# A change to a kernel

A Trainium2 kernel in raw Bass. Each change is traced through the code before it is run; then its result is given, and at the end why.

## The inputs

From the reference program:

~~~python
D_MODEL = 1024
BATCH = 1
SEQ = 1024
DEPTH = 1
ATT_HEADS = 8
ATT_HEAD_DIM = 64
ATT_WIDTH = ATT_HEADS * ATT_HEAD_DIM
Q_BLOCK = 128
FORGET_BIAS_CENTER = 2.0
GM_GROUPS = 4
GM_GROUP_DIM = 128
GM_WIDTH = GM_GROUPS * GM_GROUP_DIM
GM_CHUNK = 128
PEER_HEADS = 8
PEER_KEY_DIM = 256
PEER_HALF = PEER_KEY_DIM // 2
N_KEYS = 128
N_EXPERTS = N_KEYS * N_KEYS
PEER_TOPK = 16
PEER_TOK_BLOCK = 128
IN_COLS = 3 * ATT_WIDTH + ATT_HEADS + 2 * GM_WIDTH + 2 * D_MODEL
SPLIT_POINTS = (ATT_WIDTH, 2 * ATT_WIDTH, 3 * ATT_WIDTH, 3 * ATT_WIDTH + ATT_HEADS,
                3 * ATT_WIDTH + ATT_HEADS + 2 * GM_WIDTH,
                3 * ATT_WIDTH + ATT_HEADS + 2 * GM_WIDTH + D_MODEL)
EPS = 1e-6
kernel_name = "fox_gmlp_peer_adaln_hybrid"
_drawn_inputs = setup_inputs
def setup_inputs(seed: int = 0) -> dict:
    key = jax.random.key(seed)
    ks = jax.random.split(key, 20)
    nrm = jax.random.normal
    L, D = DEPTH, D_MODEL
    return {
        "x": nrm(ks[0], (BATCH, SEQ, D), jnp.float32),
        "c": nrm(ks[1], (BATCH, D), jnp.float32),
        "w_mod": nrm(ks[2], (L, D, 6 * D), jnp.float32) * (0.5 * D ** -0.5),
        "b_mod": nrm(ks[3], (L, 6 * D), jnp.float32) * 0.02,
        "norm1_g": 1.0 + 0.05 * nrm(ks[4], (L, D), jnp.float32),
        "w_in": nrm(ks[5], (L, D, IN_COLS), jnp.float32) * D ** -0.5,
        "b_forget": FORGET_BIAS_CENTER + 0.5 * nrm(ks[6], (L, ATT_HEADS), jnp.float32),
        "ln_v_g": 1.0 + 0.05 * nrm(ks[7], (L, GM_WIDTH), jnp.float32),
        "w_spatial": nrm(ks[8], (L, GM_GROUPS, GM_CHUNK, GM_CHUNK), jnp.float32) * GM_CHUNK ** -0.5,
        "b_spatial": 1.0 + 0.1 * nrm(ks[9], (L, GM_GROUPS, GM_CHUNK), jnp.float32),
        "w_branch_a": nrm(ks[10], (L, ATT_WIDTH, D), jnp.float32) * ATT_WIDTH ** -0.5,
        "w_branch_b": nrm(ks[11], (L, GM_WIDTH, D), jnp.float32) * GM_WIDTH ** -0.5,
        "w_out": nrm(ks[12], (L, D, D), jnp.float32) * D ** -0.5,
        "norm2_g": 1.0 + 0.05 * nrm(ks[13], (L, D), jnp.float32),
        "w_query": nrm(ks[14], (L, D, PEER_HEADS * PEER_KEY_DIM), jnp.float32) * D ** -0.5,
        "sub_keys": nrm(ks[15], (L, PEER_HEADS, 2, N_KEYS, PEER_HALF), jnp.float32) * PEER_HALF ** -0.5,
        "expert_u": nrm(ks[16], (L, N_EXPERTS, D), jnp.float32) * D ** -0.5,
        "expert_v": nrm(ks[17], (L, N_EXPERTS, D), jnp.float32) * PEER_HEADS ** -0.5,
        "final_g": 1.0 + 0.05 * nrm(ks[18], (D,), jnp.float32),
    }
def setup_inputs(seed=0):
    import zlib
    import numpy as np
    out = dict(_drawn_inputs(seed))
    spreads = {}
    factors = {'b_mod': 3.358,
     'norm1_g': 4.522,
     'b_forget': 2.716,
     'ln_v_g': 8.0,
     'b_spatial': 4.318,
     'norm2_g': 14.066}
    for name, (base, spread) in spreads.items():
        noise = np.random.default_rng([zlib.crc32(name.encode()), seed]).standard_normal(out[name].shape)
        drawn = base * np.exp(spread * noise) if base else spread * noise
        out[name] = __import__('jax').numpy.asarray(drawn.astype(out[name].dtype))
    for name, factor in factors.items():
        out[name] = (out[name] * factor).astype(out[name].dtype)
    return out
~~~

## The kernel

This version passes the check below. Parts that the changes do not touch are left out, as marked.

~~~python
from contextlib import ExitStack
import concourse.bass as bass
from concourse import mybir
F32 = mybir.dt.float32
F32R = mybir.dt.float32r
BF16 = mybir.dt.bfloat16
F16 = mybir.dt.float16
U32 = mybir.dt.uint32
ALU = mybir.AluOpType
ACT = mybir.ActivationFunctionType
AX = mybir.AxisListType
P = 128
D = 1024
SEQ = 1024
KD = D // P
TT = SEQ // P
HALF = 512
NH, DH = 8, 64
AW = NH * DH
GG, GD = 4, 128
GW = GG * GD
PH, TOPK, NKEYS = 8, 16, 128
# ... lines 23 to 30 left out
GATHERED = 3
DENSE = SEQ - GATHERED * P
HD = DENSE // 2
# ... lines 34 to 37 left out
RETRIEVE = "retrieve"
# ... lines 39 to 45 left out
        self.bank = [self.psum[:, n, :] for n in range(8)]
    def sem(self, name, lasting=False):
        stack, sems = {False: (self.early, self.early_sems), RETRIEVE: (self.second, self.second_sems)}.get(lasting, (None, None))
        s = (stack or self.ctx).enter_context(self.nc.semaphore(name))
        if stack:
            sems.append(s)
        return s
# ... lines 53 to 68 left out
    def at(self, name, kb, shape, dt=F32):
        return self.nc.alloc_sbuf_tensor_at(name, shape, dt, offset=BASE + int(kb * KB))
# ... lines 71 to 80 left out
        self.hi = core.at(name + "_hi", kb_hi, shape, F32R)
        self.lo = core.at(name + "_lo", kb_lo, shape, F32R)
class Part:
    def __init__(self, halves, at):
        self.hi, self.lo = halves.hi[:, at], halves.lo[:, at]
# ... lines 86 to 88 left out
    def __init__(self, core, tag, raw, hi, lo, cw=CW, free=4, lasting=False):
# ... lines 90 to 97 left out
        self.loaded = core.sems(f"{tag}_loaded", 2, lasting)
        self.hi_done = core.sems(f"{tag}_hi_done", 2, lasting)
        self.lo_done = core.sems(f"{tag}_lo_done", 2, lasting)
        self.products = core.sem(f"{tag}_products", lasting)
        self.evicted = core.sem(f"{tag}_evicted", lasting)
    def load(self, sp, s, i, parts, ahead=False):
# ... lines 104 to 106 left out
        for k, src in parts:
# ... lines 108 to 121 left out
    def produced(self, unit):
        return unit + 1 + self.FREE + 1
    def channels_unit(self, nc, pe, bank, s, nb, x, half, unit, kbs=range(KD), xk=0):
# ... lines 125 to 156 left out
        self.ss_done, self.ms_done, self.root_done, self.rstd_done, self.turned, self.affine, self.halved = (
            core.sem(f"{tag}_{n}") for n in ("ss_done", "ms_done", "root_done", "rstd_done", "turned", "affine", "halved"))
# ... lines 159 to 166 left out
        at = slice(half * TT // 2, (half + 1) * TT // 2)
        nc.scalar.activation(self.root[:, at], self.ss[:, at], ACT.Sqrt).then_inc(self.root_done, 1)
    def invert(self, nc, dve, half):
        at = slice(half * TT // 2, (half + 1) * TT // 2)
# ... lines 171 to 188 left out
        self.nc, self.core, self.t, self.ring, self.w_query, self.sub_keys_t, self.h = nc, core, t, ring, w_query, sub_keys_t, h
# ... lines 190 to 212 left out
    U = 8
    NC = D // CW
    def __init__(self, nc, core, t, x, w_a, w_b, w_out, y, yb_hi, yb_lo, m, h2, x2_dram, begin):
        self.nc, self.core, self.t, self.begin = nc, core, t, begin
# ... lines 217 to 224 left out
        self.gate = [core.at(f"mg_gate{b}", 184 + 8 * b, [P, 2, SEQ]) for b in range(2)]
# ... lines 226 to 234 left out
        self.loaded, self.hi_done, self.lo_done = core.sems("mg_loaded", 2), core.sem("mg_hi_done"), core.sem("mg_lo_done")
        self.products, self.evicted = core.sem("mg_products"), core.sem("mg_evicted")
# ... lines 237 to 243 left out
        self.x2_done, self.squared, self.averaged, self.rooted, self.xn_done, self.turned, self.affine, self.halved = (
            core.sem(f"ro_{n}") for n in ("x2_done", "squared", "averaged", "rooted", "xn_done", "turned", "affine", "halved"))
# ... lines 246 to 270 left out
        at = self.out_columns(c) * CW
# ... lines 272 to 385 left out
        c, b, half, side = self.units[n]
        to, k = slice(half * HALF, (half + 1) * HALF), 2 * half
# ... lines 388 to 453 left out
        c, b, half, side = self.units[n]
# ... lines 455 to 464 left out
        ops = [(a[:, k0 + k, b * P:(b + 1) * P], v[k]) for a, v in ((w.lo, hi), (w.hi, lo), (w.hi, hi)) for k in range(4)]
# ... lines 466 to 482 left out
        def turn(tile):
            pe.wait_ge(self.xn_done, tile + 1)
            if tile >= 2:
                pe.wait_ge(self.affine, tile - 1)
            for k in range(KD):
                last = nc.tensor.transpose(self.core.bank[4 + 2 * (tile % 2) + k // 4][:, (k % 4) * P:(k % 4 + 1) * P],
                                           self.xn[tile % 2][:, k * P:(k + 1) * P], self.t.ident[:])
            last.then_inc(self.turned, 1)
# ... lines 491 to 524 left out
def front(nc, core, t, x, c_in, small, b_forget, norm, ring, ring_g, w_in, w_mod_first, w_mod_rest, w_spatial, b_spatial,
          h, u_t, gv, v, yb_hi, yb_lo, y, middle, retrieve_ahead):
    staged = [core.at(f"pj_staged{k}", 160 + 2 * k, [P, HALF]) for k in range(4)]
    WM = 3
# ... lines 529 to 540 left out
    FIRST = 4
# ... lines 542 to 549 left out
    stored, qk_hi = core.sems("pj_stored", 4, True), core.sem("pj_qk_hi")
    ws_in, bs_in, wm_in = core.sem("gm_ws_in"), core.sem("gm_bs_in"), core.sems("gm_wm_in", FIRST)
    turned, var_done, root_done, wt_done, vn_done, mixed, read = (
        core.sem(f"gm_{n}") for n in ("turned", "var_done", "root_done", "wt_done", "vn_done", "mixed", "read"))
# ... lines 554 to 587 left out
    AHEAD_GATES = 2
    def place(u):
        return u // TT, u // TT % 2, TT - 1 - u % TT
# ... lines 591 to 600 left out
        half = 1 - n // 4
# ... lines 602 to 605 left out
    with nc.Block() as block:
# ... lines 607 to 706 left out
        def _(dve):
# ... lines 708 to 762 left out
            def mod_tile(m):
                for b in (2 * m, 2 * m + 1):
# ... lines 765 to 767 left out
                    else:
                        src, row = wm[(b - FIRST) % WM], silu_rest
# ... lines 770 to 946 left out
        def _(pe):
# ... lines 948 to 950 left out
            def turn(n):
                k, half = norm_units[n]
                norm.scaled(pe, half)
                if n >= 3:
                    pe.wait_ge(norm.affine, n - 2)
                for tt in range(4):
                    last = nc.tensor.transpose(core.bank[4 + n % 3][:, tt * P:(tt + 1) * P],
                                               norm.xn[:, half * 4 + tt, k * P:(k + 1) * P], t.ident[:])
                last.then_inc(norm.turned, 1)
# ... lines 960 to 1012 left out
            def gate_ops(g):
                n, half = g // 2, g % 2
                ops = [(w[:, kb, :], hh[:, kb, half * HALF:(half + 1) * HALF])
                       for w, hh in passes(ring_g.halves[n % 2], h) for kb in range(KD)]
                return [(g, m, len(ops), lhsT, rhs) for m, (lhsT, rhs) in enumerate(ops)]
            def gate(pe, ops):
# ... lines 1019 to 1058 left out
            def weigh(m, r):
# ... lines 1060 to 1066 left out
                base = m % 2 * 2 * P
# ... lines 1068 to 1087 left out
            for m in range(PAIRS):
# ... lines 1089 to 1091 left out
                if m + AHEAD_GATES < 2 * GATE_SLOTS:
                    fill, ops = gate, gate_ops(m + AHEAD_GATES)
                else:
                    k = 2 * (m + AHEAD_GATES - 2 * GATE_SLOTS)
                    fill, ops = middle.merge, middle.merge_ops(k) + middle.merge_ops(k + 1)
# ... lines 1097 to 1118 left out
        def _(act):
# ... lines 1120 to 1134 left out
            def affine(n):
# ... lines 1136 to 1138 left out
                src = core.bank[4 + n % 3][:]
# ... lines 1140 to 1213 left out
            def evict_gate(r):
                act.wait_ge(ring_g.products, ring_g.produced(r))
                act.wait_ge(stored[r % 2], 16 * (QK_USES + r // 2))
# ... lines 1217 to 1230 left out
            def raise_v(hd):
                if hd == 0:
                    act.wait_ge(ring.lo_done[LAST % 2], LAST // 2 + 2)
                elif hd == 1:
                    act.wait_ge(v_split, 2)
                    for j in (2, 3):
                        act.wait_ge(stored[j], 16 * QK_USES)
# ... lines 1238 to 1293 left out
        def _(pool):
            nc.gpsimd.memset(t.ident[:], 0.0).then_inc(idsem, 1)
            nc.gpsimd.memset(t.mask[:], 0.0).then_inc(idsem, 1)
            nc.gpsimd.memset(t.tri[:], 1.0).then_inc(idsem, 1)
            nc.gpsimd.iota(t.iota16[:], pattern=[[1, TOPK]], base=0, channel_multiplier=0,
                           allow_small_or_imprecise_dtypes=True)
            pool.wait_ge(idsem, 3)
            nc.gpsimd.affine_select(out=t.ident[:], in_=t.ident[:], compare_op=ALU.not_equal, fill=1.0, base=0,
                                    pattern=[[-1, P]], channel_multiplier=1).then_inc(consts, 1)
            nc.gpsimd.affine_select(out=t.mask[:], in_=t.mask[:], compare_op=ALU.is_ge, fill=NEG, base=0,
                                    pattern=[[-1, P]], channel_multiplier=1).then_inc(consts, 1)
            nc.gpsimd.affine_select(out=t.tri[:], in_=t.tri[:], compare_op=ALU.is_ge, fill=0.0, base=0,
                                    pattern=[[1, P]], channel_multiplier=-1).then_inc(consts, 1)
            for use in range(2 * QK_USES):
                c, j = use // 4, use % 4
                rows_at = slice(c * CW + (j % 2) * P, c * CW + (j % 2 + 1) * P)
                pool.wait_ge(qk_hi, use + 1)
                pool.dma_start(t.qk_dram[0, rows_at, (j // 2) * HALF:(j // 2 + 1) * HALF], staged_r[use % 2][:].bitcast(F32)).then_inc(stored[use % 2], 16)
                pool.wait_ge(ring.evicted, first[QK + c] + j + 1 + ring.FREE)
                pool.dma_start(t.qk_dram[1, rows_at, (j // 2) * HALF:(j // 2 + 1) * HALF],
                               staged_r[2 + use % 2][:].bitcast(F32)).then_inc(stored[2 + use % 2], 16)
            for r in range(2 * GATE_SLOTS):
                pool.wait_ge(ring_g.evicted, r + 1 + ring_g.FREE)
                pool.dma_start(t.gate_dram[(r // 2) * P:(r // 2 + 1) * P, (r % 2) * HALF:(r % 2 + 1) * HALF],
# ... lines 1318 to 1327 stand in the diff
        self.u_columns = expert_u_t
        self.u_rows = expert_u[0].rearrange("(i j) d -> j i d", j=NKEYS)
        self.dram = core.dram("ahead_dram", [self.BLOCKS, P, 2, HD])
        self.un_in, self.stored = core.sems("ah_un_in", 2, True), core.sems("ah_stored", 2, True)
        self.turned, self.hi_out, self.left, self.lo_out, self.hidden, self.gelued = (
            core.sem(f"ah_{n}", True) for n in ("turned", "hi_out", "left", "lo_out", "hidden", "gelued"))
# ... lines 1334 to 1345 stand in the diff
        self.g = [at(f"ah_g_sc{m}", 197 + 1.25 * m, [P, HD]) for m in range(2)]
        self.ut_hi, self.ut_lo = ([hh[:, :, DENSE + m * P:DENSE + (m + 1) * P] for m in range(2)] for hh in (self.h.hi, self.h.lo))
        self.turn_bank, self.hide_bank = self.core.bank[0:2], self.core.bank[2:4]
    def ut(self, ut, m, q):
# ... lines 1350 to 1373 stand in the diff
    def lower_columns(self, eng, unit_of, n):
        m = self.place(n)
        eng.wait_ge(self.raised, n + 1)
        unit_of.tensor_tensor(self.ut_lo[m], self.un[m][:], self.ut_hi[m].bitcast(F32), ALU.subtract).then_inc(self.lowered, 1)
    def load(self, sp, n, m):
# ... lines 1379 to 1393 stand in the diff
                kb = 4 * q + k
                last = self.nc.tensor.matmul(self.turn_bank[q][:, k * P:(k + 1) * P], self.un[m][:, kb * P:(kb + 1) * P], self.t.ident[:],
                                             start=k == 0, stop=k == 3, is_transpose=True, skip_group_check=True)
            last.then_inc(self.turned, 1)
    def leave(self, pe, n, m):
        for q in range(2):
            pe.wait_ge(self.hi_out, (n - self.HEADS) * 2 + (q + 1))
            self.nc.tensor.matmul(self.turn_bank[q].rearrange("p (k n) -> p k n", k=4), self.t.minus[:], self.ut(self.ut_hi, m, q),
                                  start=False, stop=True, skip_group_check=True).then_inc(self.left, 1)
    def hide(self, pe, n, m, half):
        if n < self.HEADS:
            pe.wait_ge(self.lowered, n + 1)
# ... lines 1406 to 1416 stand in the diff
            act.wait_ge(self.turned, (n - self.HEADS) * 2 + (q + 5))
            act.wait_ge(self.hidden, n * 2 + 2)
            self.nc.scalar.activation(self.ut(self.ut_hi, m, q), self.turn_bank[q].rearrange("p (k n) -> p k n", k=4),
                                      ACT.Copy).then_inc(self.hi_out, 1)
    def lower(self, act, n, m):
        for q in range(2):
            act.wait_ge(self.left, (n - self.HEADS) * 2 + (q + 1))
            self.nc.scalar.activation(self.ut(self.ut_lo, m, q), self.turn_bank[q].rearrange("p (k n) -> p k n", k=4),
                                      ACT.Copy).then_inc(self.lo_out, 1)
    def gelu(self, act, n, half, first=False):
        act.wait_ge(self.hidden, n * 2 + (half + 5))
# ... lines 1428 to 1433 stand in the diff
    def prime_scalar(self, act):
        act.sem_inc(self.lo_out, 2)
        act.sem_inc(self.gelued, 2)
def retrieve(block, nc, core, t, ring, begin, w_query, h, pick_i, pick_j, gate, ahead):
# ... lines 1438 to 1443 left out
    hots = core.at("rt_hots", 64, [P, 2 * TT * TOPK, TOPK], BF16)[:]
    hot = [hots[:, p * TT * TOPK:(p + 1) * TT * TOPK, :] for p in range(2)]
# ... lines 1446 to 1453 stand in the diff
    lowest, spare = core.at("rt_lowest", 202.5, [P, TT]), core.at("rt_spare", 202.75, [P, 8])
    placed, apart, hot_done, picked = (core.sem(f"rt_{n}", lasting=RETRIEVE) for n in ("placed", "apart", "hot_done", "picked"))
# ... lines 1456 to 1462 left out
    settled = core.sem("rt_settled", lasting=RETRIEVE)
    U = 4
    JOBS, FIRST_JOB = ahead.IN_HEADS, ahead.FIRST
    @block.sync
    def _(sp):
# ... lines 1468 to 1474 left out
        query_weights(5)
        for n in range(ahead.HEADS):
# ... lines 1477 to 1500 stand in the diff
        ring.split_lo(nc.gpsimd, pool, 1, 0, U)
        def decode(h, s):
            pl, (a, b) = place[:].rearrange("p t k -> p (t k)"), (ab[s][:, 0, :], ab[s][:, 1, :])
# ... lines 1504 to 1521 left out
            pool.drain()
            nc.gpsimd.tensor_scalar(b, b, 0.0, None, ALU.max)
# ... lines 1524 to 1543 stand in the diff
                                        ALU.mult).then_inc(picked, 1)
        ring.split_lo(nc.gpsimd, pool, 0, 1, 2 * U)
# ... lines 1546 to 1554 stand in the diff
        def units(d, half, j):
            ring.channels_unit(nc, pe, core.bank[j % 2], d % 2, j % 2, h, half, d * U + j)
        def scores(h, half):
            if h in (0, begin.FIRST_KEYS // 2) and half == 0:
                pe.wait_ge(sk_in[0 if h == 0 else 1], 16)
            pe.wait_ge(q_copied, h * U + 2 * half + 2)
            for m in range(2 * half, 2 * half + 2):
                pe.wait_ge(sc_copied, 4 + h * U + m - 1)
# ... lines 1563 to 1567 left out
        for d in range(PH):
            n = d - FIRST_JOB
            job = 0 <= n < JOBS
# ... lines 1571 to 1579 left out
            if job:
                ahead.hide(pe, n, n % 2, 1)
            scores(d, 1)
# ... lines 1583 to 1589 stand in the diff
        def exponentials(h):
            act.wait_ge(ranked, h + 1)
            nc.scalar.activation(lowest[:], best[:, :, 0], ACT.Copy, scale=-1.0)
            act.drain()
            for tt in range(TT):
                ins = nc.scalar.activation(gate[:, tt, h * TOPK:(h + 1) * TOPK], best[:, tt, :], ACT.Exp,
                                           bias=lowest[:, tt:tt + 1], accum_out=esum[:, tt, h:h + 1])
            ins.then_inc(exped, 1)
        def apart_squared(h, p):
            act.wait_ge(apart, h * 2 + (p + 1))
            nc.scalar.activation(hot[p], hot[p], ACT.Square)
            act.drain()
        def one_hot_side(h, p):
            nc.scalar.activation(hot[p], hot[p], ACT.Relu, scale=-1.0, bias=1.0).then_inc(hot_done, 1)
# ... lines 1604 to 1607 left out
        def queries(d, j):
            act.wait_ge(ring.products, ring.produced(d * U + j))
# ... lines 1610 to 1612 left out
        def score(d, half):
            if d >= 2 and half == 0:
                act.wait_ge(searched, d - 1)
            for m in range(2 * half, 2 * half + 2):
                act.wait_ge(scored, d * U + m + 1)
                nc.scalar.activation(sc[d % 2][:, 2 * m:2 * m + 2, :, :].rearrange("p t q k -> p (t q k)"), core.bank[4 + m % 2],
                                     ACT.Copy).then_inc(sc_copied, 1)
        def chunk(d, exps=None):
            n = d - FIRST_JOB
            job = 0 <= n < JOBS
            if 0 < d < PH - 1:
                ring.split_hi(nc, act, (d + 1) % 2, (d + 1) // 2, d * U)
            queries(d, 0)
# ... lines 1626 to 1643 stand in the diff
        chunk(1)
# ... lines 1645 to 1671 stand in the diff
            for r in range(len(values)):
                nc.vector.max(top[r][:, 0:8], values[r])
# ... lines 1674 to 1763 left out
        def normalise():
            dve.wait_ge(exped, PH)
# ... lines 1766 to 1781 left out
        dve.drain().then_inc(settled, 1)
        normalise()
        dve.drain().then_inc(settled, 1)
    return settled
class Scatter:
    G = 16
    def __init__(self, nc, core, t, ahead):
        self.nc, self.core, self.t, self.ahead = nc, core, t, ahead
        G, B = self.G, t.WB
        self.NG, self.GROUPS, self.TILES = B // G, DENSE // G, DENSE // B
        self.JOBS = ahead.BLOCKS - ahead.HEADS
# ... lines 1793 to 1799 stand in the diff
            for k, n in enumerate(("hj", "hi", "hg", "hl")))
        self.hot_g = [hot_g0, hot_g1]
        self.w = [core.at(f"sc_w{s}", 64 - 64 * s, [P, NKEYS, B]) for s in range(2)]
# ... lines 1803 to 1844 stand in the diff
            for g in range(GATHERED):
                nc.scalar.activation(g_gate[:, :, g], gate[:, TT - GATHERED + g, :], ACT.Copy)
        @block.vector
        def _(dve):
            for g in range(GATHERED):
                tile = TT - GATHERED + g
                last = nc.vector.scalar_tensor_tensor(out=g_row[:, :, g], in0=pick_i[:, tile, :], scalar=float(NKEYS),
# ... lines 1852 to 1859 stand in the diff
    def vector(self, dve, then):
        nc = self.nc
        keys = self.iota[:].unsqueeze(1).to_broadcast([P, self.G // 2, NKEYS, 2])
        for g in range(self.GROUPS):
            s = g % 2
# ... lines 1865 to 1871 stand in the diff
                dve.wait_ge(self.laid, 2)
            nc.vector.tensor_tensor(self.hot_i[s][:], keys, self.pairs(self.it, g), ALU.is_equal)
            if g == 0:
                dve.wait_ge(self.rounded, 1)
# ... lines 1876 to 1881 left out
    def tensor(self, pe, then):
        nc, ahead = self.nc, self.ahead
        ahead.leave(pe, *self.job(0))
        for g in range(self.GROUPS):
            pe.wait_ge(self.hot_dve, g + 1)
            for q in range(self.G // 4):
                if g >= 1:
                    pe.wait_ge(self.evicted, 4 * (g - 1) + q + 1)
                for tt in range(4):
                    pair, one = (q * 4 + tt) // 2, tt % 2
# ... lines 1892 to 1897 left out
            if k < self.JOBS and g % 3 < 2:
                ahead.hide(pe, *self.job(k), g % 3)
# ... lines 1900 to 1906 stand in the diff
    def scalar(self, act, then, between):
        ahead = self.ahead
        for g in range(self.GROUPS):
            tile = g // self.NG
            s = tile % 2
            if g % self.NG == 0 and tile >= 2:
                act.wait_ge(self.stored[s], tile // 2 * 16)
# ... lines 1914 to 1929 left out
    def store(self, eng, tile, first=0, end=NKEYS // 2, done=None):
        eng.dma_start(self.t.w_dram[first:end, :, tile:tile + 1, :].rearrange("c j b n -> j c (b n)"),
                      self.w[tile % 2][:, 2 * first:2 * end, :].rearrange("p (c e) t -> p c (e t)", e=2)).then_inc(
                          done or self.stored[tile % 2], 16)
    def stored_first(self, eng):
        eng.wait_ge(self.stored[0], (self.TILES + 1) // 2 * 16)
        eng.wait_ge(self.stored[1], (self.TILES // 2 - 1) * 16)
        eng.wait_ge(self.first_stored, 16)
    def sync(self, sp, then):
        ahead = self.ahead
        sp.wait_ge(self.turned, 2)
        sp.wait_ge(self.based, 1)
# ... lines 1942 to 1953 left out
    def stored_all(self, eng):
        for s in range(2):
            eng.wait_ge(self.stored[s], self.TILES // 2 * 16)
        eng.wait_ge(self.rows_stored, 16)
def experts(block, nc, core, t, expert_u, expert_u_t, expert_v, h, h_rows, acc, g_row, g_gate, ahead, scatter, end):
# ... lines 1959 to 1966 left out
    ROWS = 2 * GATHERED
    SLOTS = 2 * ROWS
    un = core.at("ex_un", 188, [P, 2, KD, P])
# ... lines 1970 to 1979 left out
    first_out = [[core.at(f"ex_first{j}{n}", kb + 1.25 * n, [P, HD]) for n in range(4)] for j, kb in enumerate((180, 172))]
    FIRST_TURN = scatter.GROUPS - scatter.NG
    FIRST_PARTS = ((1, 2), (3, 4), (5, 6, 7), (8, 9), (10, 11), (12, 13), (14, 15, 16), (17, 18), (19, 20), (21, 22), (23, 24, 25), (26, 27))
    PEELED = len(FIRST_PARTS) // PERIOD
    u_row = [core.at(f"ex_u_row{k}", 140 + 4 * k, [P, D]) for k in range(3)]
    v_row = [core.at(f"ex_v_row{k}", 152 + 4 * k, [P, D]) for k in range(3)]
    row = [core.at(f"ex_row{s}", 199.5 + s / 16, [P, 2 * ROWS], U32) for s in range(3)]
    dot, act_dot, coef = (core.at(f"ex_{n}", 199.6875 + k / 16, [P, ROWS]) for k, n in enumerate(("dot", "act_dot", "coef")))
    v_rows = expert_v[0].rearrange("(i j) d -> j i d", j=NKEYS)
    gates = g_gate[:].rearrange("p n g -> p (n g)")
    un_in, vn_in, w_in = core.sem("ex_un_in"), core.sem("ex_vn_in"), core.sems("ex_w_in", 2)
    h_rows_in = core.sem("ex_h_rows_in")
    u_row_in, v_row_in = core.sems("ex_u_row_in", 3), core.sems("ex_v_row_in", 3)
    u_hi, u_lo, v_hi, v_lo, hidden, gelued, weighed, c_hi, c_lo, summed, added = (
        core.sem(f"ex_{n}") for n in ("u_hi", "u_lo", "v_hi", "v_lo", "hidden", "gelued", "weighed", "c_hi", "c_lo",
                                      "summed", "added"))
    row_used, dot_gelued, pre_in, cleared, indexed, carried = (
        core.sem(f"ex_{n}") for n in ("row_used", "dot_gelued", "pre_in", "cleared", "indexed", "carried"))
# ... lines 1998 to 2029 left out
    def rows_in(c, k):
        return c * 32 + 16 * (k // 3 + 1)
# ... lines 2032 to 2035 left out
    def load_u(sp, i, j, first=False):
# ... lines 2037 to 2039 left out
        sp.dma_start(un[:, 0:n].rearrange("p e k x -> p (e k x)"),
                     expert_u_t[bass.ds(c, 1), :, 0:n, :].rearrange("c p e f -> p (c e f)")).then_inc(un_in, 16)
# ... lines 2042 to 2049 left out
    def load_pre(sp, i, second=False):
        sp.wait_ge(c_lo, i * (4 * PERIOD) + ((16 if second else 8) + PRIME))
        n = i + (ahead.EVERY - LATE) if second else i
        for half in range(2):
# ... lines 2054 to 2061 left out
    def _(sp):
# ... lines 2063 to 2080 left out
        for half in range(2):
            sp.wait_ge(ahead.stored[half], ahead.BLOCKS * 16)
        scatter.stored_all(sp)
        def step(i, j):
# ... lines 2085 to 2094 left out
        sp.wait_ge(hidden, ALL_HIDDEN)
# ... lines 2096 to 2099 left out
    def _(pool):
        u_all, v_all = expert_u[0], expert_v[0]
        def gather(all_rows, to, s, col, done):
            nc.gpsimd.indirect_dma_start(to[:], None, all_rows, bass.IndirectOffsetOnAxis(row[s][:, col:col + 1], 0)).then_inc(done, 16)
        def refill(c, s, slot, all_rows, to, col, done):
            pool.wait_ge(row_used, c * SLOTS + slot)
            if slot == 1:
                pool.wait_ge(indexed, c + 2)
            pool.sem_inc(carried, 1)
            gather(all_rows, to[col % 3], s, col, done[col % 3])
        def rows(c, s, last=False):
            for k in range(3):
                refill(c, s, 2 * k + 1, u_all, u_row, 3 + k, u_row_in)
                refill(c, s, 2 * k + 2, v_all, v_row, k, v_row_in)
            for k in range(3):
                if not last:
                    refill(c, s, 2 * k + 7, u_all, u_row, ROWS + k, u_row_in)
                refill(c, s, 2 * k + 8, v_all, v_row, 3 + k, v_row_in)
        pool.wait_ge(scatter.copied, 4 * (scatter.GROUPS - 1))
        pool.wait_ge(indexed, 1)
        pool.sem_inc(carried, 1)
        for k in range(3):
            gather(u_all, u_row[k], 2, k, u_row_in[k])
        pool.wait_ge(scatter.copied, 4 * scatter.GROUPS)
        with pool.Fori(0, NSTEP // 2 - 1) as i:
            for s in range(2):
                rows(i * 2 + s, s)
        rows(NSTEP - 2, 0)
        rows(NSTEP - 1, 1, last=True)
        end.gpsimd(pool)
    @block.tensor
    def _(pe):
# ... lines 2132 to 2134 left out
        def hide(n, bank):
            e, half = n // 2, n % 2
            ops = [(ut(a, e, k), b[:, k, half * HD:(half + 1) * HD])
                   for a, b in ((h.lo, h.hi), (h.hi, h.lo), (h.hi, h.hi)) for k in range(KD)]
            for m, (lhsT, rhs) in enumerate(ops):
                last = nc.tensor.matmul(core.bank[bank][:, 0:HD], lhsT, rhs, start=m == 0, stop=m == len(ops) - 1)
            last.then_inc(hidden, 1)
        def share(s, odd, tt, out, kept, v):
            ops = [(a[s if e < 2 else odd][e % 2][:, tt * P:(tt + 1) * P], b(e))
# ... lines 2144 to 2159 left out
        def step(i, j, held, hiding=True, v=in_turn, odd=1):
# ... lines 2161 to 2174 left out
            banks = share_banks(j, units(j + 2) if hiding else 4)
# ... lines 2176 to 2208 left out
    def _(act):
# ... lines 2210 to 2239 left out
        def upper_block(i, j, e, last=False):
# ... lines 2241 to 2246 left out
        def gelu(i, j, banks):
            for n in range(4):
                if n < units(j):
                    act.wait_ge(hidden, before(i, j, n + 1 + PRIME))
                    if n < 2:
                        act.wait_ge(c_lo, i * (4 * PERIOD) + (4 * j + (n - 1 if j % 2 else n - 3) + PRIME))
                    elif j % 2 == 0:
                        act.wait_ge(c_lo, i * (4 * PERIOD) + (4 * j + n - 1 + PRIME))
                    nc.scalar.activation(x(j, n)[:], core.bank[banks[n]][:, 0:HD], ACT.Gelu_apprx_tanh).then_inc(gelued, 1)
                if j % 2 == 0 and n % 2:
                    upper_block(i, j, n // 2)
# ... lines 2258 to 2267 left out
        def prepare_rows(r, half, s, n=2 * ROWS):
# ... lines 2269 to 2271 left out
        def step(i, j, splitting=False, hides=None, parts=None):
# ... lines 2273 to 2303 left out
        for half in range(2):
# ... lines 2305 to 2333 left out
        for half in range(2):
# ... lines 2335 to 2340 left out
    def _(dve):
# ... lines 2342 to 2373 left out
        def lower_block(i, j, e, last=False):
# ... lines 2375 to 2400 left out
        def pair(c, k, first=False):
# ... lines 2402 to 2406 left out
        def shares(i, j, banks, splitting=0, part=None, first=False):
# ... lines 2408 to 2477 left out
        def step(i, j, parts=None, first=False):
# ... lines 2479 to 2508 left out
        def add(j, n):
            to = acc[:, KEPT + n, j % 2 * HALF:(j % 2 + 1) * HALF]
            dve.wait_ge(summed, (NI * PERIOD + j) * NU + (n + 1 + PRIME))
            banks = share_banks(1, units(3)) if j == 1 else share_banks(j)
# ... lines 2513 to 2528 left out
        self.nc, self.core, self.t, self.final_g, self.acc, self.out = nc, core, t, final_g, acc, out
        self.xs = core.at("fi_xs", 40, [P, 2, HALF])
        self.products = [core.at(f"fi_product{k}", 148 + 2 * k, [P, HALF]) for k in range(2)]
# ... lines 2532 to 2539 left out
        self.summed, self.rooted, self.normed, self.stored = (core.sem(f"fi_{n}") for n in ("summed", "rooted", "normed", "stored"))
# ... lines 2541 to 2589 left out
        whole, half = slice(0, D), (slice(0, HALF), slice(HALF, D))
# ... lines 2591 to 2645 left out
        core = Core(nc, ctx)
# ... lines 2647 to 2661 left out
        ring = WeightRing(core, "pj", (112, 120), (128, 136), (144, 152))
# ... lines 2663 to 2682 left out
        pick_i, pick_j, gate = (core.at(f"pick{k}", 184 + 4 * k, [P, TT, P]) for k in range(3))
        ahead = Ahead(nc, core, t, expert_u, expert_u_t, h2)
# ... lines 2685 to 2712 left out
    turned = np.asarray(inputs["w_mod"])[0].T.reshape(6, KD, P, D)
# ... lines 2714 to 2723 left out
~~~

## The check

Each version is built for the chip and then run in the instruction-level simulator with its race detector on. The run must end, and the outputs must be finite and agree with the reference within bounds. A version can fail by a data race, a semaphore race, a deadlock, NaN or inf, wrong values, a read of memory that it has not written, or a refusal by the build. The simulator fills memory that was never written with NaN and refuses most reads of bytes that still belong to an earlier tile.

## Change 1, to the kernel above

~~~diff
--- before.py
+++ after.py
@@ -1318,10 +1318,10 @@
                                staged[r % 2][:]).then_inc(stored[r % 2], 16)
             middle.gpsimd(pool)
 class Ahead:
-    FIRST, IN_HEADS, IN_TAIL = 2, 6, 6
+    FIRST, IN_HEADS, IN_TAIL = 2, 6, 7
     HEADS = IN_HEADS + IN_TAIL
     EVERY = NKEYS // 8
-    EXTRA = 8
+    EXTRA = 9
     BLOCKS = EVERY + EXTRA
     def __init__(self, nc, core, t, expert_u, expert_u_t, h):
         self.nc, self.core, self.t, self.h = nc, core, t, h
@@ -1334,12 +1334,14 @@
         self.raised, self.lowered = core.sem("ah_raised", RETRIEVE), core.sem("ah_lowered", RETRIEVE)
     def place_heads(self):
         at = self.core.at
-        self.un = [at(f"ah_un_rt{m}", (136, 140, 160, 164)[m], [P, KD, P]) for m in range(4)]
+        self.un = [at(f"ah_un_rt{m}", kb, [P, KD, P]) for m, kb in enumerate((136, 140, 160, 164, 8, 24, 72))]
         self.g = [at(f"ah_g_rt{m}", kb, [P, HD]) for m, kb in enumerate((22.5, 196))]
-        self.ut_hi, self.ut_lo = ([at(f"ah_{n}{m}", kb + 4 * m, [P, KD, P], F32R)[:] for m in range(2)] + [
-            hh[:, :, DENSE + m * P:DENSE + (m + 1) * P] for m in range(2)] for n, kb, hh in (("hi", 88, self.h.hi), ("lo", 136, self.h.lo)))
+        self.ut_hi, self.ut_lo = ([at(f"ah_{n}{m}", kb, [P, KD, P], F32R)[:] for m, kb in enumerate(places)] for n, places in (
+            ("hi", (88, 92, 168, 172, 12, 28, 76)), ("lo", (136, 140, 160, 164, 8, 24, 72))))
         self.hide_bank = (self.core.bank[7], self.core.bank[2])
+        self.last = (self.ut_lo[6], self.ut_hi[6], self.hide_bank[1], self.g[1])
         self.un_first = at("ah_un_first", 180, [P, D])
+        self.iota = at("sc_iota", 199.5, [P, NKEYS, 2], F16)
     def place_scatter(self):
         at = self.core.at
         self.un = [self.un_first, at("ah_un_sc", 184, [P, D])]
@@ -1350,24 +1352,33 @@
         return ut[m][:, 4 * q:4 * q + 4, :]
     def block(self, n):
         return n * 8 + 7 if n < self.EVERY else (n - self.EXTRA) * 8 + 3
-    TAIL_PLACES = (0, 2, 1, 3, 0, 1)
+    TAIL_PLACES = (0, 2, 3, 4, 1, 5, 6)
     def place(self, n):
         return self.TAIL_PLACES[n - self.IN_HEADS] if n >= self.IN_HEADS else n % 2
     def before(self, n):
         return max(k for k in range(-2, n) if self.place(k) == self.place(n))
     def wait_place(self, eng, n):
         eng.wait_ge(self.hidden, self.before(n) * 2 + 6)
+    TAIL_LOADS = (1, 2, 3, 0, 4, 5, 6)
+    def columns_in(self, n):
+        if n < self.IN_HEADS:
+            return self.un_in[n % 2], n // 2 * 16 + 16
+        turn = self.IN_HEADS + self.TAIL_LOADS.index(n - self.IN_HEADS)
+        return self.un_in[turn % 2], turn // 2 * 16 + 16
+    def rows_in(self, k):
+        return self.un_in[k % 2], ((self.HEADS + 1 - k % 2) // 2 + k // 2) * 16 + 16
     def load_columns(self, sp, n):
         m = self.place(n)
+        loaded, count = self.columns_in(n)
         if m < 2:
             self.wait_place(sp, n)
         if n >= self.IN_HEADS:
-            sp.wait_ge(self.un_in[n % 2], n // 2 * 16)
+            sp.wait_ge(loaded, count - 16)
         step, e = divmod(self.block(n), 2)
-        sp.dma_start(self.un[m][:].rearrange("p k x -> p (k x)"), self.u_columns[step, :, e, :]).then_inc(self.un_in[n % 2], 16)
+        sp.dma_start(self.un[m][:].rearrange("p k x -> p (k x)"), self.u_columns[step, :, e, :]).then_inc(loaded, 16)
     def raise_columns(self, act, n):
         m = self.place(n)
-        act.wait_ge(self.un_in[n % 2], n // 2 * 16 + 16)
+        act.wait_ge(*self.columns_in(n))
         if m < 2:
             self.wait_place(act, n)
         self.nc.scalar.activation(self.ut_hi[m], self.un[m][:], ACT.Copy).then_inc(self.raised, 1)
@@ -1379,15 +1390,14 @@
         sp.wait_ge(self.turned, (n - self.HEADS) * 2 + 2)
         sp.dma_start(self.un[m][:], self.u_rows[:, bass.ds(self.block(n), 1), :].rearrange("j a d -> j (a d)")).then_inc(self.un_in[m], 16)
     def load_first(self, sp):
-        m = self.HEADS % 2
-        sp.wait_ge(self.hidden, (self.HEADS - 2) * 2 + 6)
-        sp.wait_ge(self.un_in[m], self.HEADS // 2 * 16)
-        sp.dma_start(self.un_first[:], self.u_rows[:, self.block(self.HEADS), :]).then_inc(self.un_in[m], 16)
+        loaded, count = self.rows_in(0)
+        sp.wait_ge(loaded, count - 16)
+        sp.dma_start(self.un_first[:], self.u_rows[:, self.block(self.HEADS), :]).then_inc(loaded, 16)
     def store(self, sp, n, half):
         sp.wait_ge(self.gelued, n * 2 + (half + 3))
         sp.dma_start(self.dram[bass.ds(n, 1), :, half, :].rearrange("a e t -> e (a t)"), self.g[half][:]).then_inc(self.stored[half], 16)
-    def turn(self, pe, n, m, pair):
-        pe.wait_ge(self.un_in[m], pair * 16 + 16)
+    def turn(self, pe, n, m):
+        pe.wait_ge(*self.rows_in(n - self.HEADS))
         for q in range(2):
             pe.wait_ge(self.lo_out, (n - self.HEADS) * 2 + (q + 1))
             for k in range(4):
@@ -1406,11 +1416,12 @@
         else:
             pe.wait_ge(self.lo_out, (n - self.HEADS) * 2 + 4)
         pe.wait_ge(self.gelued, n * 2 + (half + 1))
+        self.multiply(pe, self.ut_lo[m], self.ut_hi[m], self.hide_bank[half], half)
+    def multiply(self, pe, lo, hi, bank, half):
         to = slice(half * HD, (half + 1) * HD)
-        ops = [(a[:, k, :], b[:, k, to]) for a, b in ((self.ut_lo[m], self.h.hi), (self.ut_hi[m], self.h.lo), (self.ut_hi[m], self.h.hi))
-               for k in range(KD)]
+        ops = [(a[:, k, :], b[:, k, to]) for a, b in ((lo, self.h.hi), (hi, self.h.lo), (hi, self.h.hi)) for k in range(KD)]
         for i, (lhsT, rhs) in enumerate(ops):
-            last = self.nc.tensor.matmul(self.hide_bank[half][:, 0:HD], lhsT, rhs, start=i == 0, stop=i == len(ops) - 1)
+            last = self.nc.tensor.matmul(bank[:, 0:HD], lhsT, rhs, start=i == 0, stop=i == len(ops) - 1)
         last.then_inc(self.hidden, 1)
     def upper(self, act, n, m):
         for q in range(2):
@@ -1428,6 +1439,15 @@
         if not first:
             act.wait_ge(self.stored[half], n * 16)
         self.nc.scalar.activation(self.g[half][:], self.hide_bank[half][:, 0:HD], ACT.Gelu_apprx_tanh).then_inc(self.gelued, 1)
+    def hide_last(self, pe):
+        pe.wait_ge(self.gelued, self.HEADS * 2)
+        lo, hi, bank, _ = self.last
+        self.multiply(pe, lo, hi, bank, 1)
+    def gelu_last(self, act):
+        act.wait_ge(self.hidden, self.HEADS * 2 + 4)
+        act.wait_ge(self.stored[1], (self.HEADS - 1) * 16)
+        _, _, bank, g = self.last
+        self.nc.scalar.activation(g[:], bank[:, 0:HD], ACT.Gelu_apprx_tanh).then_inc(self.gelued, 1)
     def prime_tensor(self, pe):
         pe.sem_inc(self.turned, 4)
         pe.sem_inc(self.hidden, 4)
@@ -1446,8 +1466,8 @@
     top = (core.at("rt_top", 197.25, [P, TT, TOPK])[:], core.bank[6][:, 0:TT * TOPK].rearrange("p (t k) -> p t k", k=TOPK))
     top_f = [core.at(f"rt_top_f{s}", (198, 19)[s], [P, TT, 2, TOPK]) for s in range(2)]
     top_i = [x[:].bitcast(U32) for x in top_f]
-    best, place = core.at("rt_best", 199, [P, TT, TOPK]), core.at("rt_place", 199.5, [P, TT, TOPK], U32)
-    shifted_place = core.at("rt_shifted_place", 200, [P, TT * TOPK], U32)
+    best, place = core.at("rt_best", 199, [P, TT, TOPK]), core.at("rt_place", 200, [P, TT, TOPK], U32)
+    shifted_place = core.at("rt_shifted_place", 85.5, [P, TT * TOPK], U32)
     ab = [core.at(f"rt_ab{s}", (201, 20)[s], [P, 2, TT * TOPK]) for s in range(2)]
     place_f, eighth, less = (core.at(f"rt_part{k}", 21 + k / 2, [P, TT * TOPK]) for k in range(3))
     esum, einv = core.at("rt_esum", 202, [P, TT, PH]), core.at("rt_einv", 202.25, [P, TT * PH])
@@ -1477,24 +1497,25 @@
             if n + 2 < JOBS:
                 ahead.load_columns(sp, n + 2)
             if n == JOBS - 2:
+                sp.wait_ge(ring.lo_done[0], PH // 2 + 1)
+                sp.wait_ge(ring.products, ring.produced((PH - 1) * U - 1))
+                ahead.load_columns(sp, JOBS + 1)
+                ahead.load_columns(sp, JOBS + 2)
+                sp.wait_ge(ring.hi_done[1], PH // 2 + 1)
+                sp.wait_ge(ring.lo_done[1], PH // 2 + 1)
+                ahead.load_columns(sp, JOBS + 3)
                 ahead.load_columns(sp, JOBS)
-                sp.wait_ge(ring.hi_done[0], PH // 2 + 1)
-                sp.wait_ge(ring.lo_done[0], PH // 2 + 1)
-                ahead.load_columns(sp, JOBS + 1)
+            ahead.store(sp, n, 0)
             if n == JOBS - 1:
-                ahead.load_columns(sp, JOBS + 2)
-                ahead.load_columns(sp, JOBS + 3)
-            if JOBS <= n < JOBS + 3 and n != JOBS + 1:
-                ahead.load_columns(sp, JOBS + (4 if n == JOBS else 5))
-            for half in range(2):
-                ahead.store(sp, n, half)
+                sp.wait_ge(ring.products, ring.produced(PH * U - 1))
+                ahead.load_columns(sp, JOBS + 4)
+                ahead.load_columns(sp, JOBS + 5)
+                ahead.load_columns(sp, JOBS + 6)
+            ahead.store(sp, n, 1)
             if n + 6 < PH:
                 query_weights(n + 6)
-            if n == ahead.HEADS - 2:
-                sp.wait_ge(ring.products, ring.produced((PH - 1) * U - 1))
+            if n == JOBS:
                 ahead.load_first(sp)
-        for half in range(2):
-            sp.wait_ge(ahead.stored[half], ahead.HEADS * 16)
     @block.gpsimd
     def _(pool):
         pool.sem_inc(ring.lo_done[1], 1)
@@ -1524,20 +1545,15 @@
             pool.drain()
             if h >= 1:
                 pool.wait_ge(concluded, h)
-            if h == PH - 2:
-                ahead.lower_columns(pool, nc.gpsimd, JOBS + 1)
-                ahead.lower_columns(pool, nc.gpsimd, JOBS + 2)
             for p in range(2):
                 nc.gpsimd.tensor_tensor(hot[p], ab[s][:, p, :].unsqueeze(2).to_broadcast([P, TT * TOPK, TOPK]),
                                         t.iota16[:].unsqueeze(1).to_broadcast([P, TT * TOPK, TOPK]),
                                         ALU.subtract).then_inc(apart, 1)
             if h + 3 < PH:
                 ring.split_lo(nc.gpsimd, pool, (h + 3) % 2, (h + 3) // 2, (h + 3) * U)
-            if h < PH - 2:
-                ahead.lower_columns(pool, nc.gpsimd, h + 1)
+            for n in range(h + 1, h + (4 if h == PH - 3 else 2)) if h < PH - 2 else (JOBS + 3,):
+                ahead.lower_columns(pool, nc.gpsimd, n)
             for p in range(2):
-                if h == PH - 2:
-                    ahead.lower_columns(pool, nc.gpsimd, JOBS + 3 + p)
                 hot4 = hot[p].rearrange("p (t k) a -> p t k a", t=TT)
                 pool.wait_ge(hot_done, h * 2 + (p + 1))
                 nc.gpsimd.tensor_tensor(hot4, hot4, top_f[s][:, :, p, :].unsqueeze(2).to_broadcast([P, TT, TOPK, TOPK]),
@@ -1546,9 +1562,13 @@
         ahead.lower_columns(pool, nc.gpsimd, 0)
         for d in range(PH - 1):
             decode(d, d % 2)
+            if d == 0:
+                nc.gpsimd.iota(ahead.iota[:], pattern=[[1, NKEYS], [0, 2]], base=0, channel_multiplier=0,
+                               allow_small_or_imprecise_dtypes=True)
             if d == 1:
                 core.clear_early(pool)
-        ahead.lower_columns(pool, nc.gpsimd, JOBS + 5)
+        for n in range(JOBS + 4, JOBS + 7):
+            ahead.lower_columns(pool, nc.gpsimd, n)
     @block.tensor
     def _(pe):
         ahead.prime_tensor(pe)
@@ -1583,7 +1603,8 @@
         for k in range(ahead.IN_TAIL):
             n = JOBS + k
             for half in range(2):
-                ahead.hide(pe, n, ahead.place(n), half)
+                if (k, half) != (ahead.IN_TAIL - 1, 1):
+                    ahead.hide(pe, n, ahead.place(n), half)
     @block.scalar
     def _(act):
         ahead.prime_scalar(act)
@@ -1626,18 +1647,21 @@
             if 0 <= n + 1 <= JOBS:
                 ahead.raise_columns(act, n + 1)
             queries(d, 1)
+            if d == PH - 1:
+                ahead.raise_columns(act, JOBS + 1)
+                ahead.raise_columns(act, JOBS + 2)
             score(d, 0)
             if d == 0:
                 ring.split_hi(nc, act, 1, 0, 0)
             if exps is not None:
                 one_hot(exps)
             queries(d, 2)
+            if d == PH - 1:
+                ahead.gelu(act, n, 0)
             queries(d, 3)
             score(d, 1)
-            if d == PH - 1:
-                ahead.raise_columns(act, JOBS + 1)
             if job:
-                for half in range(2):
+                for half in range(1 if d == PH - 1 else 0, 2):
                     ahead.gelu(act, n, half, first=n == 0)
         chunk(0)
         nc.scalar.activation(t.minus[:], t.ident[:], ACT.Copy, scale=-1.0)
@@ -1645,27 +1669,29 @@
         for h in range(PH - 2):
             exponentials(h)
             chunk(h + 2, h)
-        ahead.raise_columns(act, JOBS + 2)
+        ahead.raise_columns(act, JOBS + 3)
         ahead.gelu(act, JOBS, 0)
+        exponentials(PH - 2)
         ahead.gelu(act, JOBS, 1)
-        ahead.raise_columns(act, JOBS + 3)
-        exponentials(PH - 2)
+        apart_squared(PH - 2, 0)
         ahead.gelu(act, JOBS + 1, 0)
-        apart_squared(PH - 2, 0)
+        one_hot_side(PH - 2, 0)
+        apart_squared(PH - 2, 1)
         ahead.gelu(act, JOBS + 1, 1)
-        one_hot_side(PH - 2, 0)
+        one_hot_side(PH - 2, 1)
         ahead.gelu(act, JOBS + 2, 0)
-        apart_squared(PH - 2, 1)
+        ahead.raise_columns(act, JOBS + 4)
+        ahead.raise_columns(act, JOBS + 5)
         ahead.gelu(act, JOBS + 2, 1)
-        ahead.raise_columns(act, JOBS + 4)
-        one_hot_side(PH - 2, 1)
+        ahead.raise_columns(act, JOBS + 6)
         ahead.gelu(act, JOBS + 3, 0)
-        ahead.raise_columns(act, JOBS + 5)
         ahead.gelu(act, JOBS + 3, 1)
+        ahead.gelu(act, JOBS + 4, 0)
         exponentials(PH - 1)
-        for k in (4, 5):
-            for half in range(2):
-                ahead.gelu(act, JOBS + k, half)
+        ahead.gelu(act, JOBS + 4, 1)
+        ahead.gelu(act, JOBS + 5, 0)
+        ahead.gelu(act, JOBS + 5, 1)
+        ahead.gelu(act, JOBS + 6, 0)
     @block.vector
     def _(dve):
         def top16(values, rest, top, top_i, then=None):
@@ -1793,7 +1819,7 @@
         assert 3 * self.JOBS <= self.GROUPS
         self.it, self.jt = core.at("sc_it", 172, [P, SEQ], F16), core.at("sc_jt", 174, [P, SEQ], F16)
         self.gp = [core.at(f"sc_g{k}", 176 + 2 * k, [P, SEQ], F16) for k in range(2)]
-        self.iota = core.at("sc_iota", 196, [P, NKEYS, 2], F16)
+        self.iota = ahead.iota
         places = [*range(140, 172, 4)]
         self.hot_j, self.hot_i, hot_g0, hot_g1 = (
             [core.at(f"sc_{n}{s}", places[4 * s + k], [P, G // 2, NKEYS, 2], F16) for s in range(2)]
@@ -1803,42 +1829,40 @@
         self.copied, self.hot_dve, self.evicted = (core.sem(f"sc_{n}") for n in ("copied", "hot_dve", "evicted"))
         self.stored, self.first_stored = core.sems("sc_stored", 2), core.sem("sc_first_stored")
         self.rows_stored = core.sem("sc_rows_stored")
-        self.turned, self.iota_done, self.rounded, self.laid, self.based = (
-            core.sem(f"sc_{n}") for n in ("turned", "iota_done", "rounded", "laid", "based"))
+        self.turned, self.rounded, self.laid, self.based = (
+            core.sem(f"sc_{n}") for n in ("turned", "rounded", "laid", "based"))
         self.FIRST_STEPS, self.ROW_STEPS = 4, (TT - GATHERED) * D // (2 * B)
     GATE_SCALE = 2.0 ** 15
     def prepare(self, block, pick_i, pick_j, gate, g_row, g_gate, settled):
         nc, core, t, ahead = self.nc, self.core, self.t, self.ahead
         core_turned = self.turned
-        banks = {"j": 2, "i": 6, "gate": 4}
+        banks = {"j": 4, "i": 6, "gate": 4}
         def left(of):
             return core.psum[:, banks[of]:banks[of] + 2, :].rearrange("p b n -> p (b n)")
         self.left = left("gate")
-        @block.gpsimd
-        def _(pool):
-            pool.wait_ge(ahead.stored[1], ahead.HEADS * 16)
-            nc.gpsimd.iota(self.iota[:], pattern=[[1, NKEYS], [0, 2]], base=0, channel_multiplier=0,
-                           allow_small_or_imprecise_dtypes=True).then_inc(self.iota_done, 1)
         @block.tensor
         def _(pe):
-            n, m = self.job(0)
-            ahead.turn(pe, n, m, n // 2)
-            pe.wait_ge(ahead.gelued, 2 * ahead.HEADS + 2)
-            for of, src in (("j", pick_j), ("i", pick_i), ("gate", gate)):
-                if of == "gate":
-                    pe.wait_ge(settled, 2)
-                else:
-                    pe.wait_ge(settled, 1)
+            ahead.turn(pe, *self.job(0))
+            def turn_picks(of, src):
                 for half in range(2):
                     for k in range(4):
                         last = nc.tensor.transpose(core.bank[banks[of] + half][:, k * P:(k + 1) * P], src[:, half * 4 + k, :], t.ident[:])
                 last.then_inc(core_turned, 1)
+            pe.wait_ge(settled, 1)
+            turn_picks("j", pick_j)
+            pe.wait_ge(ahead.gelued, 2 * ahead.HEADS + 1)
+            turn_picks("i", pick_i)
+            ahead.hide_last(pe)
+            pe.wait_ge(settled, 2)
+            pe.wait_ge(self.laid, 1)
+            turn_picks("gate", gate)
         @block.scalar
         def _(act):
             ahead.upper(act, *self.job(0))
             for a, (of, dst) in enumerate((("j", self.jt), ("i", self.it))):
                 act.wait_ge(core_turned, a + 1)
                 nc.scalar.activation(dst[:], left(of), ACT.Copy).then_inc(self.laid, 1)
+            ahead.gelu_last(act)
             act.wait_ge(core_turned, 3)
             nc.scalar.activation(self.gp[0][:], left("gate"), ACT.Copy, scale=self.GATE_SCALE).then_inc(self.rounded, 1)
             ahead.lower(act, *self.job(0))
@@ -1852,8 +1876,7 @@
                                                       in1=pick_j[:, tile, :], op0=ALU.mult, op1=ALU.add)
             last.then_inc(self.based, 1)
     def job(self, k):
-        n = self.ahead.HEADS + k
-        return n, n % 2
+        return self.ahead.HEADS + k, k % 2
     def pairs(self, v, g):
         return v[:, g * self.G:(g + 1) * self.G].rearrange("p (a b) -> p a b", b=2).unsqueeze(2).to_broadcast(
             [P, self.G // 2, NKEYS, 2])
@@ -1865,7 +1888,6 @@
             if g >= 2:
                 dve.wait_ge(self.copied, 4 * (g - 1))
             else:
-                dve.wait_ge(self.iota_done, 1)
                 dve.wait_ge(self.laid, 1)
             nc.vector.tensor_tensor(self.hot_j[s][:], keys, self.pairs(self.jt, g), ALU.is_equal)
             if g == 0:
@@ -1900,7 +1922,7 @@
             if k + 1 < self.JOBS and g % 3 >= 1:
                 n, m = self.job(k + 1)
                 if g % 3 == 1:
-                    ahead.turn(pe, n, m, n // 2)
+                    ahead.turn(pe, n, m)
                 else:
                     ahead.leave(pe, n, m)
             then(g)
~~~

### Trace

1. The hunks, in order.
   - `IN_TAIL` 6→7 and `EXTRA` 8→9: HEADS 13, BLOCKS 16+9=25.
   - `place_heads`: seven places. `un`/`lo` at 136, 140, 160, 164, 8, 24, 72; `hi` at 88, 92, 168, 172, 12, 28, 76. `self.last` is added, and `sc_iota` goes to 199.5.
   - `TAIL_PLACES`, `TAIL_LOADS`, `columns_in`, `rows_in`: new `un_in` arithmetic.
   - `load_first` loses its `hidden` wait; `turn` uses `rows_in`.
   - `hide` is split into `multiply`; `hide_last` and `gelu_last` are added on bank 2.
   - `rt_place` goes to 200, `rt_shifted_place` to 85.5.
   - Retrieve, SP: loads reordered; the closing `stored` waits are removed.
   - Retrieve, Pool: lowers moved, iota issued after `decode(0)`. PE skips the last half. ACT is reordered.
   - Scatter: the Pool block with its `stored[1]` wait and `iota_done` is removed; j transposes use banks 4,5; `job` returns `k % 2`.

2. Block indices. n=15 gives 127. n=16 gives (16-9)*8+3=59, and n=24 gives 123. Scatter JOBS = 25-13 = 12, and 3*12=36 ≤ GROUPS = 640/16 = 40, so the assert holds.

3. `un_in` counts. Heads 0..5 put 48 on each semaphore. The tail issues 7, 8, 9, 6, 10, 11, 12 with turns 6..12:
   - n=7 gives [0],64; n=8 gives [1],64; n=9 gives [0],80; n=6 gives [1],80.
   - n=10 gives [0],96; n=11 gives [1],96; n=12 gives [0],112.
   - `rows_in(0)` is [0], (14//2)*16+16=128; `rows_in(1)` is [1], (13//2)*16+16=112.

   Column totals are 112 and 96, so the row counts follow exactly. Each tail load waits `count - 16`, so no two tail loads share a semaphore in flight.

4. Can SP at n=4 deadlock? It waits for `lo_done[0]` 5, the d=6 products, then `hi_done[1]` and `lo_done[1]` 5. The last comes from Pool in `decode(4)`, before that call's lower of n=5. ACT's `gelu(4, ·)` needs `stored` 64, the stores of n≤3, already issued. `load_columns(6)` waits `before(6)`=4, hidden 14 = 4+10, produced by `hide(4,1)`. No cycle.

5. SP at n=5: `store(5,0)` needs gelued 13, supplied by the `gelu` moved ahead of `queries(7,3)`. Load 10 (place 1) waits hidden 5*2+6=16, which is `hide(5,1)`. `store(5,1)` then follows, and `gelu(6,1)` needs it only later.

6. Raise and lower order. ACT raises 6, 7, 8 in chunk 7, then 9, 10, 11, 12. Pool lowers 6..8 in `decode(5)` (raised 9), 9 in `decode(6)` (raised 10), then 10..12. Both run in number order, so `raised >= n+1` names the right block. ACT raises 9 before `apart_squared(6,0)`, so Pool is not stuck.

7. Did `load_first` lose a guard on 180..184? It is issued at n=6 after `store(6,1)`, which waits gelued 16. That follows `hide(6,1)`, which PE issues after every query and score matmul. MATMULs complete in program order per the Trainium skill's TensorE page, so PE readers are finished.

8. `hide_last`. It waits gelued 26 = 2+24, so `gelu(11,1)` has left bank 2. Its operands are place 6, lowered before `hide(12,0)`. `gelu_last` waits hidden 30 = 4+26, correct, and `stored[1]` 192, the store of n=11. `store(12,1)` waits gelued 28, supplied by `gelu_last`.

9. Banks in `prepare`. The i transposes take 6,7 after gelued 27, when `gelu(12,0)` has read bank 7. The gate transposes reuse 4,5 after `laid` 1. Scatter's `hide(13,0)` uses bank 2 and waits `lo_out` 4, which ACT's `lower` supplies after `gelu_last`. All are ordered.

10. The removed waits on `stored` and `iota_done`: SP's `stored[half] >= HEADS * 16`, Pool's `stored[1] >= HEADS*16` before iota, and DVE's `iota_done`. What did they protect? `g_rt1` is at 196 and holds HD=320 fp32 = 1280 B = 1.25 KB, so 196..197.25. `ah_g_sc0` is at 197+1.25*0, so 197..198.25. They share 197..197.25, which is 256 bytes per partition.

11. The last reader of `g_rt1` is the DMA `store(12,1)`, which raises `stored[1]` to 208. The first write of `g_sc0` is `gelu(act, 13, 0)`, which waits `hidden` 31 and `stored[0] >= 13*16`. That covers `store(12,0)`, whose source is at 22.5, and says nothing of `stored[1]`.

12. Does another chain carry `stored[1]` 208? Before the change, Pool waited on `stored[1] >= HEADS*16` and incremented `iota_done`; DVE waited for that before the first `hot_j`; PE waited `hot_dve` 1 before group 0 and its first `hide`; ACT waited `hidden`. Now DVE waits only `laid`, from ACT copies issued before `gelu_last`. PE's `hide(13,0)` needs `hot_dve`, `lo_out` and `gelued`, none from that DMA. SP no longer waits either, and the skill's DMA page says that two DMAs through the same engine are not ordered. `gelu_last` itself triggers this store, so the DMA begins after it. Lines 1914-1929 and 1942-1953 are left out; the printed methods carry no such wait.

13. A second place: `sc_iota` at 199.5..200 is read by DVE for all 40 groups, while `ex_row2` sits at 199.625 and `ex_dot` at 199.6875. Pool gathers through `row[2]` right after `copied` 4*39 and `indexed` 1, so that row may be filled before the last iota reads. The writer's place is left out, so this remains open. What sits at 85.5 is left out too.

14. Weighing. Counts, places and banks close. The removed `stored[1]` chain leaves the DMA read of 197..197.25 unordered with ACT's write in job 13, on any schedule the race detector judges by ordering. The iota overlap would be another race, but its deciding line is unseen. The forecast is a data race, with some doubt from the omitted scatter lines.

Verdict before the run: it fails with a data race (chance of passing: 25 in 100).

### Result

The version failed with a data race.

~~~text
RaceCondition: Single-core race (core 0)
WRITE(ah_g_sc0_11840) without proper synchronization with prior op READ(ah_g_rt1_8063) that updates ah_stored1 to 208, but this WRITE only waited on ah_stored1 >= 192. The prior op is SDMA packets on HWDGE queue of SP (qSPDynamicHW) engines 0,1,2,3,4,5,6,7,8,9,10,11,12,13,14,15 (#225 on engine 0).
Prior Instruction I-8216 :  SP DMACopy wait:S[ah_gelued]>=28 out=[dt.float32@ahead_dram_set+983360:[[640, 128], [1, 320]]] in=[dt.float32@ah_g_rt1_8063_set:[[320, 128], [1, 320]]] queue=qSPDynamicHW mode=Copy oob_is_err=True cce_op=AluOpType.bypass single_packet=False ant_dge_precooked=True  update:S[ah_stored1]+=16
Current Instruction I-17115 : ACT Activation wait:S[ah_stored0]>=208 out=[dt.float32@ah_g_sc0_11840_set:[[320, 128], [1, 320]]] in=[dt.float32@psum_set+1024:[[4096, 128], [1, 320]], 0, 1, 0] func=ActivationFunctionType.Gelu_apprx_tanh  update:S[ah_gelued]++1
~~~

## Trying a fix

Steps 10 to 12 found it: `store(12, 1)`, I-8216, reads `ah_g_rt1` and raises `ah_stored1` to 208. I-17115 writes `ah_g_sc0` after `ah_stored0>=208`; ACT's 192 comes from `gelu_last`. ACT must wait for 208 before job 13.

~~~diff
--- before.py
+++ after.py
@@ -1867,4 +1867,5 @@
             nc.scalar.activation(self.gp[0][:], left("gate"), ACT.Copy, scale=self.GATE_SCALE).then_inc(self.rounded, 1)
             ahead.lower(act, *self.job(0))
+            act.wait_ge(ahead.stored[1], ahead.HEADS * 16)
             for g in range(GATHERED):
                 nc.scalar.activation(g_gate[:, :, g], gate[:, TT - GATHERED + g, :], ACT.Copy)
~~~

ACT now sees all 13 * 16 = 208 counts before writing `g_sc0`. `gelu_last` precedes the wait and supplies the 28 that the store needs, so no cycle arises; the next increment of `stored[1]` follows job 13's write. No space moves. The main doubt is step 13: `sc_iota` shares 199.5 to 200 with `ex_row2` and its neighbours, whose writers are left out, so a second race may be hidden. Chance of passing: 70 in 100.

The patched version failed with a data race.

~~~text
RaceCondition: Single-core race (core 0)
WRITE(ex_row2_12008) without proper synchronization with prior op READ(sc_iota_8079) which is DVE instruction #2110, but this WRITE is only synchronized with DVE instructions through #2106.
Prior Instruction I-19389 : DVE TensorTensor out=[dt.float16@sc_hi0_11850_set:[[2048, 128], [1, 2048]]] in=[dt.float16@sc_iota_8079_set:[[256, 128], [0, 8], [1, 256]], dt.float16@sc_it_11844_set+608:[[1024, 128], [2, 8], [0, 128], [1, 2]]] op=AluOpType.is_equal 
Current Instruction I-17605 : ACT Activation out=[dt.uint32@ex_row2_12008_set:[[12, 128], [1, 12]]] in=[dt.float32@g_row_11842_set:[[384, 128], [1, 12]], 0, 1, 0] func=ActivationFunctionType.Copy  update:S[ex_indexed]++1
~~~

### A second try, on top of the first

The first fault is gone; another that it hid shows. In `is_equal` over `hot_i[0]`, `sc_it` at 608 means group 38, as 38 * 16 = 608. That DVE read of `sc_iota` is #2110; ACT has seen DVE only through #2106 when it writes `ex_row2`. The change moved `sc_iota` from 196 to 199.5..200; `ex_row2` starts at 199.625, and `ex_row0`, `ex_row1`, `ex_dot`, `ex_act_dot` and `ex_coef` share the range. A repair must give the iota bytes that experts leave alone through group 39. Place 196 was such a place before the change. Swapping three places frees it: `sc_iota` at 196..196.5, `ah_g_rt1` at 196.5..197.75, `rt_top` at 199.5..200. A wait in ACT could stall groups DVE still needs.

~~~diff
--- before.py
+++ after.py
@@ -1336,5 +1336,5 @@
         at = self.core.at
         self.un = [at(f"ah_un_rt{m}", kb, [P, KD, P]) for m, kb in enumerate((136, 140, 160, 164, 8, 24, 72))]
-        self.g = [at(f"ah_g_rt{m}", kb, [P, HD]) for m, kb in enumerate((22.5, 196))]
+        self.g = [at(f"ah_g_rt{m}", kb, [P, HD]) for m, kb in enumerate((22.5, 196.5))]
         self.ut_hi, self.ut_lo = ([at(f"ah_{n}{m}", kb, [P, KD, P], F32R)[:] for m, kb in enumerate(places)] for n, places in (
             ("hi", (88, 92, 168, 172, 12, 28, 76)), ("lo", (136, 140, 160, 164, 8, 24, 72))))
@@ -1342,5 +1342,5 @@
         self.last = (self.ut_lo[6], self.ut_hi[6], self.hide_bank[1], self.g[1])
         self.un_first = at("ah_un_first", 180, [P, D])
-        self.iota = at("sc_iota", 199.5, [P, NKEYS, 2], F16)
+        self.iota = at("sc_iota", 196, [P, NKEYS, 2], F16)
     def place_scatter(self):
         at = self.core.at
@@ -1464,5 +1464,5 @@
     hots = core.at("rt_hots", 64, [P, 2 * TT * TOPK, TOPK], BF16)[:]
     hot = [hots[:, p * TT * TOPK:(p + 1) * TT * TOPK, :] for p in range(2)]
-    top = (core.at("rt_top", 197.25, [P, TT, TOPK])[:], core.bank[6][:, 0:TT * TOPK].rearrange("p (t k) -> p t k", k=TOPK))
+    top = (core.at("rt_top", 199.5, [P, TT, TOPK])[:], core.bank[6][:, 0:TT * TOPK].rearrange("p (t k) -> p t k", k=TOPK))
     top_f = [core.at(f"rt_top_f{s}", (198, 19)[s], [P, TT, 2, TOPK]) for s in range(2)]
     top_i = [x[:].bitcast(U32) for x in top_f]
~~~

The three tensors take 0.5, 1.25 and 0.5 KB and fill bytes that they already held among themselves, so the printed space total is unchanged. `sc_iota` no longer meets the expert rows; `ah_g_rt1` still meets `ah_g_sc0`, now over 197..197.75, which the added 208 wait orders. The risk left is an omitted earlier user of 196 still live when Pool issues the iota, or a further fault in the experts. That weighs moderately. Chance of passing: 77 in 100.

The patched version passed the check.

The run confirms the wait and the three places together; neither the swap alone nor the patched version on a chip was tested. The patch cures both faults. ACT gives up overlapping its `g_gate` copies with the last head store, and `sc_iota` returns to 196, though its early issue stays. The stalled-groups remark was untested. The second try's "must" is too strict. Neither repair is the only kind: places that do not overlap would end the first fault too, and a row write ordered after the last iota read would end the second.

## Why change 1 failed

The rule for the first fault is the message's, backed by the Trainium skill's DMA page: only the full completion count shows that a DMA is done. Before the change Pool waited for `ahead.stored[1]` ahead of its iota, `iota_done` carried that through DVE to PE's products, and SP waited on both halves. A chip has the same unordered read and write, so the stored block could be corrupted; whether the timing ever allows it was not tested.

The second fault follows another rule: a tile that lives through a phase may share bytes with a later tile only if its last read of each shared byte is ordered before that tile's first write of it. Before the change the place itself kept the two apart: the iota ended at 196.5, well below the row tiles, so no wait was needed.

The trace in hindsight. Steps 10 to 12 decided the first fault: they named the shared bytes, the reading store, the writer's waits and the removed chain. The first message bears them out, with the 192 of step 8. One sentence of step 12 is too narrow: DVE does not wait only for `laid`. Before it completes group 0 it also waits for `rounded` 1, from an ACT copy issued after `gelu_last`. That copy does not wait for the DMA either, so the conclusion stands.

Step 12 leaned on scatter lines left out; the first message settles that ACT had no later wait on `ah_stored1`. Step 13 left its overlap open because the writer's place was unseen. The second message settles it: ACT writes row 2 without being ordered after the iota read of group 38. The patched version no longer has that overlap, as its iota is at 196..196.5.

To carry over. When a change removes a block whose wait guarded one buffer, list every other buffer that the wait protected through later semaphores, and for each find what still orders the work that the wait covered before the next access that conflicts with it. When a change moves a buffer, compare its new range with every tile that has an access ordered neither before the buffer's first write nor after its last read, and with every tile written before that first write and read after that last read.
